# A change to a kernel

A Trainium2 kernel in Tile. Each change is traced through the code before it is run; then its result is given, and at the end why.

## The inputs

From the reference program:

~~~python
D_MODEL = 1024
BATCH = 1
SEQ = 256
DEPTH = 2
CHUNK = 64
Q_BLOCK = 128
N_GROUPS = 4
GROUP_WIDTH = D_MODEL // N_GROUPS
D_MIX = N_GROUPS * GROUP_WIDTH
HEAD_DIM = 64
N_HEADS_G = GROUP_WIDTH // HEAD_DIM
DIFF_D = HEAD_DIM // 2
Q_LORA = 256
KV_LORA = 128
QK_NOPE = 64
QK_ROPE = 32
V_HEAD = HEAD_DIM
ROPE_THETA = 10000.0
IDX_HEADS = 8
IDX_DIM = 32
TOPK_MAX = 256
BAND_CHUNKS = 8
REL_CLIP = 128
D_FF = 2816
N_EXPERTS = 8
TOP_K = 2
D_FF_EXPERT = 3584
N_DENSE = (DEPTH + 1) // 2
N_MOE = DEPTH // 2
EPS = 1e-6
IN_LAYOUT = (
    ('a_q', N_HEADS_G * 2 * DIFF_D), ('a_k', N_HEADS_G * 2 * DIFF_D), ('a_v', N_HEADS_G * 2 * DIFF_D),
    ('b_qd', Q_LORA), ('b_kvd', KV_LORA), ('b_kr', QK_ROPE),
    ('c_q', GROUP_WIDTH), ('c_k', GROUP_WIDTH), ('c_v', GROUP_WIDTH),
    ('c_qi', IDX_HEADS * IDX_DIM), ('c_ki', IDX_DIM), ('c_wi', IDX_HEADS),
    ('d_q', GROUP_WIDTH), ('d_k', GROUP_WIDTH), ('d_v', GROUP_WIDTH),
)
DEPTH_2 = 1
GRID_W = 64
CTX_LEN = 256
def setup_inputs(seed=0):
    out = dict(first_inputs(seed))
    for name, value in second_inputs(seed + 1).items():
        if name != "x":
            out[name + "_2"] = value
    return out
def setup_inputs(seed=0):
    import zlib
    import numpy as np
    out = dict(_drawn_inputs(seed))
    spreads = {}
    factors = {'diff_lambda': 3.683,
     'mla_q_norm_g': 8.0,
     'mla_kv_norm_g': 3.783,
     'band_rel_bias': 3.748,
     'norm_mix_2': 8.0,
     'norm_ffn_2': 8.0,
     'qk_conv_b_2': 200.0,
     'mlstm_norm_2': 30.576,
     'attn_sink_2': 8.0,
     'ffn_conv_b_2': 23.379}
    for name, (base, spread) in spreads.items():
        noise = np.random.default_rng([zlib.crc32(name.encode()), seed]).standard_normal(out[name].shape)
        drawn = base * np.exp(spread * noise) if base else spread * noise
        out[name] = jnp.asarray(drawn.astype(out[name].dtype))
    for name, factor in factors.items():
        out[name] = (out[name] * factor).astype(out[name].dtype)
    return out
~~~

## The kernel

This version passes the check below. Parts that the changes do not touch are left out, as marked.

~~~python
import math
from contextlib import ExitStack
import numpy as np
import concourse.bass as bass
import concourse.tile as tile
from concourse import mybir
F32 = mybir.dt.float32
F32R = mybir.dt.float32r
I32 = mybir.dt.int32
U32 = mybir.dt.uint32
BF16 = mybir.dt.bfloat16
AF = mybir.ActivationFunctionType
OP = mybir.AluOpType
AX = mybir.AxisListType
PSUM = bass.MemoryType.PSUM
P = 128
D = 1024
S = 256
KD = D // P
EPS = 1e-6
NEG = -1e30
HD = 64
D_FF = 2816
N_E = 8
F_E = 3584
CUT_PRIO = 500
# ... lines 27 to 32 stand in the diff
COLS = {}
_n = 0
for _name, _w in (("c", 8), ("c_2", 8), ("c_ctx", 8),
                  ("mixg0", 8), ("mixg1", 8), ("ffng0", 8), ("ffng1", 8), ("mixg2", 8), ("ffng2", 8),
                  ("adab0", 48), ("adab1", 48), ("adab2", 48), ("fng1", 8), ("fng2", 8),
                  ("mlag0", 3), ("mlag1", 3),
# ... lines 39 to 44 left out
for _name, _w in (("ident", 128), ("dist", 256), ("ropeb", 256), ("tri", 128), ("iota", 128)):
# ... lines 46 to 48 left out
class Kern:
    def __init__(self, ctx, tc, a, dbg=None):
        self.fillers, self.hold = [], []
        self.ctx, self.tc, self.nc, self.a, self.dbg = ctx, tc, tc.nc, a, dbg or {}
        pool = lambda name, bufs, **k: ctx.enter_context(tc.tile_pool(name=name, bufs=bufs, **k))
        self.cp = pool("consts", 1)
        self.raws = pool("raws", RAWS)
        self.sp = pool("split", 4)
        self.wk = pool("work", 2)
        self.sm = pool("small", 4)
        self.ps = pool("ps", 2, space=PSUM)
        self.b1c = ExitStack()
        self.b1 = self.b1c.enter_context(tc.tile_pool(name="b1", bufs=1))
# ... lines 62 to 65 left out
    def mm(self):
        return self.ps.tile([P, 512], F32, name="mm")
    def big(self):
        return self.ps.tile([P, 1024], F32, name="big")
    def sml(self):
        return self.ps.tile([P, 512], F32, name="sml")
    def raw(self, a, b):
        t = self.raws.tile([P, 2048], F32, name="raw")
        return t[:, :a * b].rearrange("p (a b) -> p a b", a=a)
    def load_cols(self, w, c0, c1):
        v = self.raw(8, c1 - c0)
        self.nc.sync.dma_start(v, w[:, c0:c1].rearrange("(k p) c -> p k c", p=P))
        return v
    def load_rows(self, w, r0, nk, c0=0, c1=D):
        v = self.raw(nk, c1 - c0)
        self.nc.sync.dma_start(v, w[r0:r0 + nk * P, c0:c1].rearrange("(k p) c -> p k c", p=P))
        return v
# ... lines 83 to 94 stand in the diff
        if axis == "c":
            n = min(1024 // a, b)
            for c0 in range(0, b, n):
                u = self.hilo(a, n)
                self.cut(*u, src[:, :, c0:c0 + n])
                units.append(u)
            def get(k, c0, c1):
                u = units[c0 // n]
                c = c0 // n * n
                return [t[:, k, c0 - c:c1 - c] for t in u]
        else:
            n = max(1, 1024 // b)
            for k0 in range(0, a, n):
                u = self.hilo(min(n, a - k0), b)
                self.cut(*u, src[:, k0:k0 + n, :])
                units.append(u)
            def get(k, c0, c1):
                return [t[:, k % n, c0:c1] for t in units[k // n]]
        return get
# ... lines 114 to 116 left out
    def mm3_T(self, out, w, X, c0, c1, k0=0, nk=KD, start=True, stop=True):
        xh, xl = X
        mm = self.nc.tensor.matmul
        for k in range(nk):
            wh, wl = w(k, c0, c1)
            mm(out, wh, xh[:, k0 + k, :], start=start and k == 0, stop=False)
            mm(out, wh, xl[:, k0 + k, :], start=False, stop=False)
            mm(out, wl, xh[:, k0 + k, :], start=False, stop=stop and k == nk - 1)
    def mm3_N(self, out, w, X, t0, c0, c1, k0=0, nk=KD, start=True, stop=True):
        xh, xl = X
        mm = self.nc.tensor.matmul
        for k in range(nk):
            wh, wl = w(k, c0, c1)
            mm(out, xh[:, k0 + k, t0:t0 + P], wh, start=start and k == 0, stop=False)
            mm(out, xh[:, k0 + k, t0:t0 + P], wl, start=False, stop=False)
            mm(out, xl[:, k0 + k, t0:t0 + P], wh, start=False, stop=stop and k == nk - 1)
    def rsqrt(self, m, scale):
        nc = self.nc
        n = m.shape[1]
        x = self.tiny(16)[:, :n]
        ti = self.tiny(16, I32)[:, :n]
        y = self.tiny(16)[:, :n]
        t = self.tiny(16)[:, :n]
        nc.vector.tensor_scalar(x, m, scale, EPS, op0=OP.mult, op1=OP.add)
        nc.vector.tensor_scalar(ti, x.bitcast(I32), 1, None, op0=OP.logical_shift_right)
        nc.vector.tensor_scalar(y.bitcast(I32), ti, -1.0, float(0x5F3759DF), op0=OP.mult, op1=OP.add)
        for _ in range(3):
            nc.vector.tensor_mul(t, y, y)
            nc.vector.scalar_tensor_tensor(t, t, -0.5, x, op0=OP.mult, op1=OP.mult)
            nc.vector.scalar_tensor_tensor(y, t, 1.5, y, op0=OP.add, op1=OP.mult)
        return y
    def rsqrt2(self, x):
        nc = self.nc
        ti, y, h, u = self.tiny(2, I32), self.tiny(2), self.tiny(2), self.tiny(2)
        nc.vector.tensor_scalar(ti, x.bitcast(I32), 1, None, op0=OP.logical_shift_right)
        nc.vector.tensor_scalar(y.bitcast(I32), ti, -1.0, float(0x5F3759DF), op0=OP.mult, op1=OP.add)
        nc.vector.tensor_scalar(h, x, -0.5, None, op0=OP.mult)
        for _ in range(3):
            for b in range(2):
                yb, ub = y[:, b:b + 1], u[:, b:b + 1]
                nc.vector.tensor_scalar(ub, h[:, b:b + 1], yb, yb, op0=OP.mult, op1=OP.mult)
            for b in range(2):
                yb, ub = y[:, b:b + 1], u[:, b:b + 1]
                self.rs_end = nc.vector.tensor_scalar(yb, ub, 1.5, yb, op0=OP.add, op1=OP.mult)
        return y
# ... lines 162 to 164 left out
    def prologue(self):
        nc, a, cp = self.nc, self.a, self.cp
        self.cols = cp.tile([P, N_COLS], F32, name="cols")
# ... lines 168 to 172 left out
        self.ident = self.const[:, CONST["ident"][0]:CONST["ident"][1]]
        self.tri = self.const[:, CONST["tri"][0]:CONST["tri"][1]]
        self.iota = self.const[:, CONST["iota"][0]:CONST["iota"][1]]
        self.ones = cp.tile([P, P], F32, name="ones")
        nc.vector.memset(self.ones, 1.0)
        self.zeros = cp.tile([P, P], BF16, name="zeros")
        nc.vector.memset(self.zeros, 0.0)
        self.eb = cp.tile([P, 2, 2], F32, name="eb")
        nc.vector.memset(self.eb, 0.0)
        for b in range(2):
            nc.vector.memset(self.eb[:, b, b:b + 1], 1.0)
        sc = cp.tile([P, 24], F32, name="silu_c")
        nc.scalar.activation(sc, self.cols[:, 0:24], AF.Silu)
        self.cstat = []
        for l in range(2):
            t = cp.tile([P, 8, 32], F32, name=f"cstat{l}")
# ... lines 189 to 200 left out
        self.mod = [cp.tile([P, 6, 8], F32, name=f"mod{l}") for l in range(3)]
        self.modc = cp.tile([P, 2, 8], F32, name="modc")
        self.xT = cp.tile([P, KD, S], F32, name="xT")
        self.flip(x, self.xT)
    def flip(self, x, out):
        nc = self.nc
        for q in range(2):
            pt = self.big().rearrange("p (k t) -> p k t", k=4)
            for k in range(4):
                for b in range(2):
                    d0 = (4 * q + k) * P
                    nc.tensor.transpose(pt[:, k, b * P:(b + 1) * P], x[:, b, d0:d0 + P], self.ident)
            nc.scalar.activation(out[:, 4 * q:4 * q + 4, :], pt, AF.Copy)
    def ada_row(self, l, j):
        nc, a = self.nc, self.a
        w = a["ada_w"][l] if l < 2 else a["w_ada_2"][0]
        st = self.cstat[0 if l < 2 else 1]
        ps = self.sml()
        for kk in range(2):
            v = self.load_rows(w, kk * 512, 4, j * 512, (j + 1) * 512)
            for g in range(4):
                nc.tensor.matmul(ps[32 * g:32 * g + 32, :], st[:, 4 * kk + g, :], v[:, g, :],
                                 start=kk == 0, stop=kk == 1)
        row = self.wk.tile([P, 512], F32, name="arow")
        nc.scalar.activation(row, ps, AF.Copy)
        return row
    def fill(self, n=1):
        for _ in range(n):
            if self.fillers:
                self.fillers.pop(0)()
    def fill_all(self):
        self.fill(len(self.fillers))
    def plan(self, l, parts):
        for p in parts:
            for hf in range(2):
                self.fillers.append(lambda l=l, p=p, hf=hf: self.ada_cols(l, p, hf))
    def ada_cols(self, l, part, hf):
        nc = self.nc
        n = 2 if l == 2 and part < 2 else 1
        row = self.ada_row(l, 2 * part + hf)
        pt = self.sml()
        for b in range(4):
            nc.tensor.transpose(pt[:, b * P:(b + 1) * P], row[:, b * P:(b + 1) * P], self.ident)
        pt = pt.rearrange("p (b g r) -> p b g r", b=4, g=4)
        cs = slice(hf * 4, hf * 4 + 4)
        bias = self.col(f"adab{l}", part * 8 + hf * 4, 4)
        for t in range(n):
            m = (self.mod[l], self.modc)[t][:, part, cs]
            nc.vector.tensor_reduce(m, pt[:, :, :, t], axis=AX.X, op=OP.add)
            nc.vector.tensor_add(m, m, bias)
# ... lines 251 to 284 stand in the diff
        hi, lo = self.b8(), self.b8()
        for k in range(KD):
            t = self.tk()
            nc.vector.scalar_tensor_tensor(t, x[:, k, :], sc[:, k:k + 1], RS, op0=OP.mult, op1=OP.mult)
            nc.scalar.activation(hi[:, k, :], t, AF.Identity, bias=sh[:, k:k + 1])
            nc.vector.scalar_tensor_tensor(lo[:, k, :], t, sh[:, k:k + 1], hi[:, k, :], op0=OP.add, op1=OP.subtract)
        return hi, lo
    def next_norm(self, sc, sh):
        X = []
        return X, lambda st: X.extend(self.norm_out(self.xT, self.stat_rs(st), sc, sh))
    def b8(self):
        return self.wk.tile([P, KD, S], F32R, name="b8", bufs=4)
    def tiny(self, n, dt=F32):
        return self.sm.tile([P, 16], dt, name="tiny", bufs=32)[:, :n]
    def t4(self, pool, shape):
        return pool.tile(shape, F32, name="t4", bufs=self.nb[0])
    def t2(self, pool, shape):
        return pool.tile(shape, F32, name="t2", bufs=self.nb[1])
    def t1(self, pool, shape):
        return pool.tile(shape, F32, name="t1", bufs=self.nb[2])
    def projT(self, src, X, n=256, ps=None, wide=False):
        w = self.split(src, "c")
        if wide:
            ps = self.big()
        ps = (self.mm() if ps is None else ps).rearrange("p (a t) -> p a t", a=2)[:, :, :S]
# ... lines 310 to 312 left out
    def projN(self, src, X):
        w = self.split(src, "k")
        ps = self.mm().rearrange("p (a t) -> p a t", a=2)
        for b in range(2):
            self.mm3_N(ps[:, b, :src.shape[2]], w, X, b * P, 0, src.shape[2])
        return ps
    def evac(self, pool, ps, name, scale=None, eng="act", bufs=None):
        t = self.t2(pool, [P, 2, S])
        if eng == "act":
            self.nc.scalar.activation(t, ps, AF.Copy, scale=1.0 if scale is None else scale)
        elif scale is None:
            self.nc.vector.tensor_copy(t, ps)
        else:
            self.nc.vector.tensor_scalar(t, ps, scale, None, op0=OP.mult)
        return t
    def soft_pv(self, at, src, L, nm, v, kt, b, order=(0, 2, 1, 3), scale=None):
        nc = self.nc
        nb = L // P
        s = self.tiny(4)
        e = self.t4(at, [P, 4, S])[:, :, :L]
        for j in range(4):
            nc.scalar.activation(e[:, j, :], src[:, j, :], AF.Exp, bias=nm[:, j:j + 1],
                                 scale=1.0 if scale is None else scale, accum_out=s[:, j:j + 1])
        r = self.tiny(4)
# ... lines 337 to 340 left out
        for c in range(nb):
            pt = self.sml().rearrange("p (h q) -> p h q", h=4)
            for h in range(4):
                nc.tensor.transpose(pt[:, h, :], e[:, order.index(h), c * P:(c + 1) * P], self.ident)
            nc.scalar.activation(PT[:, c], pt, AF.Copy)
        po = self.sml()[:, :S].rearrange("p (a q) -> p a q", a=2)
# ... lines 347 to 351 left out
    def qk4(self, q, k, b, L):
        pl = self.big().rearrange("p (r a s) -> p r a s", r=2, a=2)[:, :, :, :L]
        for a in range(2):
            for r in range(2):
                rows = slice(64 * r, 64 * r + 64)
# ... lines 357 to 368 left out
    def proj_c(self, at, l, X, ld):
# ... lines 370 to 373 left out
        src = kw_w[:, :, None, 0:32].to_broadcast([P, 8, 4, 32])
# ... lines 375 to 440 left out
        self.nc.vector.tensor_reduce(nm, lg, axis=AX.X, op=OP.max, negate=True)
        self.soft_pv(at, lg, L, nm, v, kt, b)
    def attn_d(self, at, l, p):
# ... lines 444 to 447 left out
        src = bass.AP(tensor=rb.tensor, offset=rb.offset + l * 4 * w, ap=[[1, P], [w, 4], [1, S]])
# ... lines 449 to 459 left out
    def attn_a(self, at, l, p):
# ... lines 461 to 464 left out
        lv = sv[:, 64:192].rearrange("p (a b c) -> p a b c", a=2, b=2)
# ... lines 466 to 468 left out
        nc.vector.tensor_reduce(d2, pr, axis=AX.X, op=OP.add)
# ... lines 470 to 476 left out
        for b in (1, 0):
# ... lines 478 to 512 left out
            sq = self.t1(at, [P, 4, 64])
# ... lines 514 to 517 left out
            rs = self.rsqrt(ms, 1.0 / 64)
# ... lines 519 to 524 left out
    def proj_b(self, at, l, X, ld):
# ... lines 526 to 536 left out
        sq = [self.t1(at, [P, S]) for _ in range(3)]
# ... lines 538 to 563 left out
    def up_b(self, at, p):
        nc = self.nc
        sq, qn, kvd, kB, uq, ukv, gq, tab = p
# ... lines 567 to 574 left out
        rs = self.rsqrt(ms, 1.0 / 128)
        sq2 = self.tiny(2)
        nc.vector.tensor_scalar(sq2, rs[:, 0:2], 96 ** -0.5, None, op0=OP.mult)
        nsq = self.tiny(2)
        nc.vector.tensor_scalar(nsq, sq2, -1.0, None, op0=OP.mult)
        pb = self.sml()
        for b in range(2):
            dg = self.t1(at, [P, P])
            nc.vector.tensor_scalar(dg, self.ident, rs[:, 2 + b:3 + b], None, op0=OP.mult)
            nc.tensor.matmul(pb[:, b * P:(b + 1) * P], self.ones, dg, start=True, stop=True)
# ... lines 585 to 587 left out
        pu = self.big().rearrange("p (h t) -> p h t", h=4)
# ... lines 589 to 591 left out
        nc.scalar.activation(qB[0:64], pu[0:64], AF.Copy)
        rt = self.t4(at, [96, 4, S])
        nc.vector.tensor_mul(qB[64:96], pu[64:96], tab[64:96, None, :].to_broadcast([32, 4, S]))
        nc.vector.tensor_mul(rt[64:96], pu[96:128], tab[96:128, None, :].to_broadcast([32, 4, S]))
        nc.vector.tensor_add(qB[64:96], qB[64:96], rt[64:96])
        pu = self.big().rearrange("p (h t) -> p h t", h=4)
        for h in range(4):
            nc.tensor.matmul(pu[0:64, h, :], ukv[:, h, 0:64], kvn, start=True, stop=True)
        nc.scalar.activation(kB[0:64], pu[0:64], AF.Copy)
        v = self.t2(at, [P, 2, S])
        pv = self.mm().rearrange("p (a t) -> p a t", a=2)
        for b in range(2):
            nc.tensor.matmul(pv[:, b, :], kvn[:, b * P:(b + 1) * P], ukv[:, :, 64:128], start=True, stop=True)
        nc.scalar.activation(v, pv, AF.Copy)
        return qB, kB, v, sq2, nsq
    def attn_b(self, at, p):
        nc = self.nc
        qB, kB, v, sq2, nsq = p
        for b in (1, 0):
            L = (b + 1) * P
            pl = self.big().rearrange("p (h s) -> p h s", h=4)[:, :, :L]
# ... lines 613 to 615 left out
            nm = self.tiny(4)
            nc.vector.tensor_reduce(nm, pl, axis=AX.X, op=OP.max)
            nc.vector.tensor_scalar(nm, nm, nsq[:, b:b + 1], None, op0=OP.mult)
            self.soft_pv(at, pl, L, nm, v, 2, b, order=(0, 1, 2, 3), scale=sq2[:, b:b + 1])
    def out_proj(self, w, X, nk, gate, then, pair=False):
        nc = self.nc
        def group(k0):
            if pair and k0 >= 4:
                v = self.raw(2, D)
# ... lines 625 to 627 left out
                return k0, self.split(v, "k"), X
            return k0, self.split(self.load_rows(w, k0 * P, 2), "k"), X
        ys = self.open_rows()
        for k0 in range(0, nk - 4, 2):
            self.rows_mm(ys, [group(k0)], False)
        self.last_rows(ys, [group(k0) for k0 in range(nk - 4, nk, 2)], gate, then)
    def open_rows(self):
        bs = [self.big() for _ in range(2)]
        ys = [t[:, i * 512:(i + 1) * 512].rearrange("p (i t) -> p i t", i=2) for t in bs for i in range(2)]
        for y in ys:
            self.nc.tensor.matmul(y, self.zeros, self.zeros[:, 0:1, None].to_broadcast([P, 2, S]),
                                  start=True, stop=False)
        return ys
    def rows_mm(self, ys, groups, stop, us=range(4)):
        for u in us:
            for i in range(2):
                c0 = (2 * u + i) * P
                for n, (k0, sp, X) in enumerate(groups):
                    self.mm3_T(ys[u][:, i, :], sp, X, c0, c0 + P, k0=k0, nk=2, start=False,
                               stop=stop and i == 1 and n == len(groups) - 1)
    def last_rows(self, ys, groups, gate, then):
        st = []
# ... lines 650 to 665 stand in the diff
        self.oT = (self.b8(), self.b8())
        self.nb = (6, 8, 8)
        with self.tc.tile_pool(name=f"at{l}", bufs=2) as at:
            def ld(c0, n=256):
                v = self.load_cols(w, c0, c0 + n)
                self.fill()
                return v
            T = lambda c, sc=None: self.evac(at, self.projT(ld(c), X), "t", scale=sc)
# ... lines 674 to 693 left out
    def ffn0(self, X, then):
        nc, a = self.nc, self.a
        w1, w3, w2 = a["ffn_w1"][0], a["ffn_w3"][0], a["ffn_w2"][0]
        def up(fp, f):
            v1 = self.load_cols(w1, f * 256, (f + 1) * 256)
            v3 = self.load_cols(w3, f * 256, (f + 1) * 256)
            v2 = self.load_rows(w2, f * 256, 2)
            self.fill()
            pa = self.projT(v1, X, wide=f == 0)
            pb = self.projT(v3, X, ps=self.sml())
            return self.act_mul(fp, pa, pb, AF.Silu), v2
        self.ffn(up, self.mod[0][:, 5, :], then)
    def ffn(self, up, gate, then):
        nf = D_FF // 256
        with self.tc.tile_pool(name="ff", bufs=2) as fp:
            prev = []
            for f in range(nf):
                prev.append(up(fp, f))
                if f == 0:
                    ys = self.open_rows()
                if len(prev) == 2 and f < nf - 1:
                    h, v = prev.pop(0)
                    self.rows_mm(ys, [(0, self.split(v, "k"), h)], False)
            self.last_rows(ys, [(0, self.split(v, "k"), h) for h, v in prev], gate, then)
    def moe_route(self, mp):
        nc, a = self.nc, self.a
        mod = self.mod[1]
        tok = lambda t: t.rearrange("p k t -> p (k t)").rearrange("p (b d) -> p b d", b=2)
        rw = mp.tile([P, KD, N_E], F32, name="router", bufs=1)
        nc.gpsimd.dma_start(rw, a["moe_router"][0].rearrange("(k p) e -> p k e", p=P))
        mx = mp.tile([P, 2, 8], F32, name="mx", bufs=1)
        ix = mp.tile([P, 2, 8], U32, name="ix", bufs=1)
        ixf = mp.tile([P, 2, 2], F32, name="ixf", bufs=1)
        oh = mp.tile([P, 2, 2, N_E], F32, name="oh", bufs=1)
# ... lines 728 to 733 stand in the diff
            sc, sh = mod[:, 4, :], mod[:, 3, :]
# ... lines 735 to 754 stand in the diff
            for b in range(2):
# ... lines 756 to 761 stand in the diff
            nc.vector.reciprocal(g[:, 2, :], g[:, 2, :])
            nc.vector.tensor_mul(g[:, 3, :], g[:, 1, :], g[:, 2, :])
            for b in range(2):
                nc.vector.tensor_scalar(comb[:, b, :], oh[:, b, 0, :], g[:, 2, b:b + 1], None, op0=OP.mult)
# ... lines 766 to 797 stand in the diff
        for b in range(2):
            for i in range(2):
                nc.vector.tensor_scalar(Sm[:, b, i, :], self.iota, pos[:, b, 2 * pair + i:2 * pair + i + 1], None,
                                        op0=OP.is_equal)
        Sf = Sm.bitcast(F32)
        n = 4 if first else 2
        XT = [[mp.tile([P, KD, P], F32R, name=n, bufs=3) for n in ("XTh", "XTl")] for _ in range(2)]
        for j, X in enumerate((Xh, Xl)):
            for k2 in range(KD // n):
                pg = (self.big() if first else self.mm()).rearrange("p (k s) -> p k s", k=n)
# ... lines 808 to 811 left out
                for i in range(2):
                    out, src = XT[i][j][:, n * k2:n * k2 + n, :], pg[:, :, i * P:(i + 1) * P]
                    if first and i == 1:
                        nc.vector.tensor_copy(out, src)
                    else:
                        nc.scalar.activation(out, src, AF.Copy)
        ST, gs = [], []
        for i in range(2):
            pt = self.sml()
            for b in range(2):
                nc.tensor.transpose(pt[:, b * P:(b + 1) * P], Sf[:, b, i, :], self.ident)
            for b in range(2):
                nc.tensor.matmul(pt[:, S:S + 1], Sf[:, b, i, :], self.comb[:, b, 2 * pair + i:2 * pair + i + 1],
                                 start=b == 0, stop=b == 1)
            st = mp.tile([P, S], F32R, name="ST", bufs=3)
            nc.vector.tensor_copy(st, pt[:, :S])
            gg = mp.tile([P, 1], F32, name="gs", bufs=4)
            nc.vector.tensor_copy(gg, pt[:, S:S + 1])
# ... lines 830 to 845 stand in the diff
                    self.exp_down(ys, nch, *prev)
                    if prev[1] == nch - 1:
# ... lines 848 to 870 stand in the diff
        nc.scalar.activation(h, ps[0], AF.Silu)
        nc.vector.tensor_mul(h, h, ps[1])
        pt = self.big()[:, :512].rearrange("p (k s) -> p k s", k=4)
        for k in range(4):
            nc.tensor.transpose(pt[:, k, :], h[:, k * P:(k + 1) * P], self.ident)
        hh = mp.tile([P, 4, P], F32R, name="hTh")
        hl = mp.tile([P, 4, P], F32R, name="hTl")
        nc.scalar.activation(hh, pt, AF.Copy)
        nc.vector.tensor_sub(hl, pt, hh)
        return hh, hl
    def exp_down(self, ys, nch, e, c, h):
        if c == 0:
            ys[e] = self.big()
        y = ys[e]
        for k in range(0, 4, 2):
            sp = self.split(self.load_rows(self.a["moe_w2"][0, e], c * 512 + k * P, 2), "k")
            for hf in range(2):
                self.mm3_N(y[:, hf * 512:(hf + 1) * 512], sp, h, 0, hf * 512, (hf + 1) * 512, k0=k, nk=2,
                           start=c == 0 and k == 0, stop=c == nch - 1 and k == 2)
    def exp_out(self, mp, y, gs):
        nc = self.nc
        yh = mp.tile([P, D], F32R, name="yh", bufs=1)
        yl = mp.tile([P, D], F32R, name="yl", bufs=1)
        for i in range(2):
            cs = slice(i * 512, (i + 1) * 512)
            nc.scalar.activation(yh[:, cs], y[:, cs], AF.Copy, scale=gs)
            nc.vector.scalar_tensor_tensor(yl[:, cs], y[:, cs], gs, yh[:, cs], op0=OP.mult, op1=OP.subtract)
        return yh, yl
    def exp_scatter(self, ST, ev, st=None):
        nc = self.nc
        for u in range(4):
            p = self.mm().rearrange("p (i t) -> p i t", i=2)
            with self.tc.manual_schedule(engines={nc.tensor.engine}):
                for i in range(2):
# ... lines 905 to 913 stand in the diff
        nc.scalar.activation(g, pa, func)
        nc.vector.tensor_mul(g, g, pb)
        hh = fp.tile([P, 2, S], F32R, name="ffh")
        hl = fp.tile([P, 2, S], F32R, name="ffl")
# ... lines 918 to 929 stand in the diff
            v = self.load_cols(w, c0, c0 + n)
            self.fill()
            return v
# ... lines 933 to 944 stand in the diff
            self.nb = (0, 2, 0)
            c2 = bp.tile([P, 3 * P + 2 * S + 2], F32, name="const2")
            nc.gpsimd.dma_start(c2, a["const2"])
            self.maskU, self.maskL, self.perm = c2[:, 0:P], c2[:, P:2 * P], c2[:, 2 * P:3 * P]
            self.cos2, self.sin2 = c2[:, 3 * P:3 * P + S], c2[:, 3 * P + S:3 * P + 2 * S]
            gbc = c2[:, 3 * P + 2 * S:3 * P + 2 * S + 1]
            sink = bp.tile([P, 8], F32, name="sink")
            nc.gpsimd.dma_start(sink, a["attn_sink_2"].to_broadcast([P, 8]))
            mg = bp.tile([P, 512], F32, name="mg")
            nc.gpsimd.dma_start(mg, a["mlstm_norm_2"].to_broadcast([P, 512]))
            gates = self.mlstm_gates(ld(2048, 16), C, X, gbc)
            h = bp.tile([P, 2, 4, P], F32, name="h")
            for i in range(2):
# ... lines 958 to 961 left out
                wv = self.split(ld(1024 + 256 * i), "k")
                for j, Y in enumerate((C, X)):
                    ps = self.mm().rearrange("p (b h d) -> p b h d", b=2, h=2)
                    for b in range(2):
                        self.mm3_N(ps[:, b], wv, Y, b * P, 0, 256)
                    for b in range(2):
                        nc.scalar.activation(v[:, 2 * j + b, :, 0:P], ps[:, b], AF.Copy)
# ... lines 969 to 972 left out
                nc.vector.tensor_mul(og, og, mg[:, None, i * 256:(i + 1) * 256].to_broadcast([P, 2, 256]))
# ... lines 974 to 976 left out
            for i in range(2):
                wq = self.raw(8, 256)
# ... lines 979 to 983 left out
            for b in range(2):
                pt = self.sml().rearrange("p (k q) -> p k q", k=4)
                for hd in range(4):
                    nc.tensor.transpose(pt[:, hd, :], h[:, b, hd, :], self.ident)
# ... lines 988 to 992 left out
    def mlstm_gates(self, wg, C, X, gbc):
# ... lines 994 to 997 left out
        for j, r in enumerate((0, 64, 32, 96)):
            self.cut(vh[:, :, r:r + 4], vl[:, :, r:r + 4], wg[:, :, 4 * j:4 * j + 4])
        ps = self.mm()
        for j, Y in enumerate((C, X)):
            self.mm3_T(ps[:, j * S:(j + 1) * S], self.pair(vh, vl), Y, 0, P)
        r0, r1 = [bp.tile([P, 4, S], F32, name="E", bufs=4).rearrange("p (a b) t -> p a (b t)", a=2)[0:64] for _ in range(2)]
        li, fr, lf, z = r0[:, 0, :], r0[:, 1, :], r1[:, 0, :], r1[:, 1, :]
        nc.vector.tensor_scalar(li, ps[0:64], gbc[0:64], None, op0=OP.add)
        gb2 = bp.tile([64, 1], F32, name="gb2")
        nc.vector.tensor_copy(gb2, gbc[64:128])
        nc.vector.tensor_scalar(fr, ps[64:128], gb2, None, op0=OP.add)
        nc.scalar.activation(lf, fr, AF.Abs)
        nc.scalar.activation(lf, lf, AF.Exp, scale=-1.0)
# ... lines 1011 to 1068 left out
    def mlstm_head(self, hd, q, k, v, gates, h):
        nc, bp = self.nc, self.bp
        cols, nM = gates
        st = self.big().rearrange("p (s t) -> p s t", s=4)
# ... lines 1073 to 1110 left out
    def mlstm_merge(self, h, og, i):
# ... lines 1112 to 1117 left out
        rs = self.rsqrt(ss, 1.0 / P)
        for n, (tb, t) in enumerate(hs):
            hv = h[:, tb, 2 * i + t, :]
# ... lines 1121 to 1135 left out
    def attn_kv(self, src, C, X):
# ... lines 1137 to 1146 left out
        for j, Y in enumerate((C, X)):
            for b in range(2):
                self.mm3_N(pv[:, 2 * j + b, :], w, Y, b * P, P, 2 * P)
        nc.scalar.activation(va, pv, AF.Copy)
        return K, va
    def attn_q(self, src, X, t0, qa):
        nc = self.nc
        ps = self.mm().rearrange("p (a t) -> p a t", a=2)
        sv = src.rearrange("p k (g i d) -> p k i g d", g=2, i=2)
        for i in range(2):
# ... lines 1157 to 1160 left out
            nc.scalar.activation(u, ps[:, i, :], AF.Copy, scale=64 ** -0.5)
            self.rope2(qa[:, t0 + i, :], u)
    def win_attn(self, b, qa, K, va, sink):
        nc, bp = self.nc, self.bp
        po = self.mm().rearrange("p (i q) -> p i q", i=4)
        sk = sink.rearrange("p (g i) -> p i g", g=2)
        for i in range(4):
            pl = self.big().rearrange("p (g s) -> p g s", g=2)
            for g in range(2):
                rows = slice(64 * g, 64 * g + 64)
# ... lines 1171 to 1173 left out
            nc.vector.tensor_add(pl[:, :, off:off + P], pl[:, :, off:off + P], mask[:, None, :].to_broadcast([P, 2, P]))
            mx = self.tiny(2)
            nc.vector.tensor_reduce(mx, pl, axis=AX.X, op=OP.max)
            nc.vector.tensor_max(mx, mx, sk[:, i, :])
            nm = self.tiny(2)
            nc.vector.tensor_scalar(nm, mx, -1.0, None, op0=OP.mult)
            es = self.tiny(2)
            nc.vector.tensor_add(es, nm, sk[:, i, :])
            nc.scalar.activation(es, es, AF.Exp)
            s = self.tiny(2)
            e = bp.tile([P, 2, 512], F32, name="E", bufs=4)
# ... lines 1185 to 1190 left out
            PT = bp.tile([P, 2, 4, P], F32, name="E", bufs=4)
            for g in range(2):
                pt = self.sml().rearrange("p (c q) -> p c q", c=4)
                for c in range(4):
                    nc.tensor.transpose(pt[:, c, :], e[:, g, c * P:(c + 1) * P], self.ident)
                nc.scalar.activation(PT[:, g], pt, AF.Copy)
# ... lines 1197 to 1201 left out
    def ffn2(self, X, then):
        nc, a = self.nc, self.a
        wu, wd = a["w_up_2"][0], a["w_down_2"][0]
        def up(fp, f):
            va = self.load_cols(wu, f * 256, (f + 1) * 256)
            vv = self.load_cols(wu, D_FF + f * 256, D_FF + (f + 1) * 256)
            v2 = self.load_rows(wd, f * 256, 2)
            pa = self.projT(va, X, wide=f == 0)
            pb = self.projT(vv, X, ps=self.sml())
# ... lines 1211 to 1214 left out
                self.conv3(u[:, i:i + 1, :], pa[:, i:i + 1, :], None, taps, self.col("fcb", t, 1))
            return self.act_mul(fp, u, pb, AF.Gelu_apprx_tanh), v2
        self.ffn(up, self.mod[2][:, 5, :], then)
    def finish(self):
        nc = self.nc
# ... lines 1220 to 1228 stand in the diff
            for b in range(2):
                pt = self.big()
                o = self.raw(2, 512)
                for i in range(2):
                    for k in range(4 * i, 4 * i + 4):
                        nc.tensor.transpose(pt[:, k * P:(k + 1) * P], xg[:, k, b * P:(b + 1) * P], self.ident)
                    src = pt[:, i * 512:(i + 1) * 512]
                    if i:
                        nc.scalar.activation(o[:, i, :], src, AF.Copy, scale=rs[:, b:b + 1])
                    else:
                        nc.vector.tensor_scalar(o[:, i, :], src, rs[:, b:b + 1], None, op0=OP.mult)
                nc.sync.dma_start(out[b], o.rearrange("p i d -> p (i d)"))
        return then
def body(tc, a, dbg=None, stop=None):
    with ExitStack() as ctx:
        k = Kern(ctx, tc, a, dbg)
        k.prologue()
        mod = lambda l, i: k.mod[l][:, i, :]
# ... lines 1247 to 1249 left out
        X = k.norm_out(k.xT, k.stats(k.xT), mod(0, 1), mod(0, 0))
        k.mix(0, X)
        X, then = k.next_norm(mod(0, 4), mod(0, 3))
        k.out_proj(a["w_out"][0], k.oT, KD, mod(0, 2), then)
        k.tap("xm0", k.xT)
        k.plan(1, (0, 1, 3, 4, 2))
        X2, then = k.next_norm(mod(1, 1), mod(1, 0))
        k.ffn0(X, then)
        k.fill_all()
        k.tap("x0", k.xT)
        k.plan(1, (5,))
        k.plan(2, (0, 1, 3, 4))
        k.mix(1, X2)
# ... lines 1263 to 1273 stand in the diff
def pack(inp):
    f = lambda n: np.asarray(inp[n])
    colv = lambda v: np.ascontiguousarray(np.asarray(v).reshape(-1, P).T)
    parts = {"c": colv(f("c")[0]), "c_2": colv(f("c_2")[0]), "c_ctx": colv(f("c_ctx_2"))}
    for l in range(2):
# ... lines 1279 to 1282 left out
    for l in range(3):
        b = f("ada_b")[l] if l < 2 else f("b_ada_2")[0]
        parts[f"adab{l}"] = np.concatenate([colv(b[j * D:(j + 1) * D]) for j in range(6)], 1)
# ... lines 1286 to 1292 left out
    put = lambda n, v: cst.__setitem__((slice(None), slice(*CONST[n])), v)
    put("ident", np.eye(P, dtype=np.float32))
# ... lines 1295 to 1302 left out
    put("tri", (t < np.arange(P)[None, :]).astype(np.float32))
# ... lines 1304 to 1310 left out
    pos = np.arange(S)
    d = np.arange(P) % 64
    coord = np.where((d < 32)[:, None], (pos // 64)[None, :], (pos % 64)[None, :]).astype(np.float32)
# ... lines 1314 to 1316 left out
    for j, r in enumerate((0, 64, 32, 96)):
# ... lines 1318 to 1323 left out
    for n in ("x", "ada_w", "ada_b", "w_ada_2", "b_ada_2", "w_in", "w_out", "mla_w_uq", "mla_w_ukv",
              "ffn_w1", "ffn_w3", "ffn_w2",
              "moe_router", "moe_w1", "moe_w3", "moe_w2", "ctx_2", "w_in_2",
# ... lines 1327 to 1329 left out
def kernel(**inputs):
# ... lines 1331 to 1337 left out
    aps["out"] = nc.dram_tensor("out_0_dram", (1, S, D), F32, kind="ExternalOutput").ap()
# ... lines 1339 to 1342 left out
~~~

## The check

Each version is built for the chip and then run in the instruction-level simulator with its race detector on. The run must end, and the outputs must be finite and agree with the reference within bounds. A version can fail by a data race, a semaphore race, a deadlock, NaN or inf, wrong values, a read of memory that it has not written, or a refusal by the build. The simulator fills memory that was never written with NaN and refuses most reads of bytes that still belong to an earlier tile. Tile gives a tile its slot at its first write; tiles of one tag take their slots in the order in which the code first writes them, while other ready work may be reordered; a deadlock over slots is found when the kernel is built.

## Change 1, to the kernel above

~~~diff
--- before.py
+++ after.py
@@ -27,6 +27,7 @@
 HOLD = 4
 NORM_PRIO = 2000
 RAWS = 8
+TK = 3
 A_Q, A_K, A_V, B_QD, B_KVD, B_KR = 0, 256, 512, 768, 1024, 1152
 C_Q, C_K, C_V, C_QI, C_KI, C_WI = 1184, 1440, 1696, 1952, 2208, 2240
 D_Q, D_K, D_V = 2248, 2504, 2760
@@ -83,12 +84,16 @@
     def hilo(self, a, b):
         return tuple(self.sp.tile([P, 1024], F32R, name=n)[:, :a * b].rearrange("p (a b) -> p a b", a=a) for n in ("hi", "lo"))
     def cut(self, hv, lv, src):
+        hold = self.hold.pop() if self.hold else ()
         with self.tc.high_priority(offset=CUT_PRIO):
-            self.nc.scalar.activation(hv, src, AF.Copy)
-            with ExitStack() as st:
-                if self.hold:
-                    st.enter_context(self.tc.issue_after(self.hold.pop().ins))
-                self.nc.vector.tensor_sub(lv, src, hv)
+            for i, out in enumerate((hv, lv)):
+                with ExitStack() as st:
+                    if hold:
+                        st.enter_context(self.tc.issue_after(hold[i].ins))
+                    if i == 0:
+                        self.nc.scalar.activation(hv, src, AF.Copy)
+                    else:
+                        self.nc.vector.tensor_sub(lv, src, hv)
     def split(self, src, axis):
         a, b = src.shape[1], src.shape[2]
         units = []
@@ -251,34 +256,32 @@
             if part in (1, 4):
                 g = self.col(("mixg" if part == 1 else "ffng") + str(l), hf * 4, 4)
                 nc.vector.scalar_tensor_tensor(m, m, 1.0, g, op0=OP.add, op1=OP.mult)
-    def stat_add(self, st, u, x):
-        nc = self.nc
-        if u == 0:
+    def stat_add(self, st, k, x):
+        nc = self.nc
+        if k == 0:
             st.append(self.sml())
-        sq = self.wk.tile([P, 2, S], F32, name="arow")
-        nc.scalar.activation(sq, x, AF.Square)
-        for i in range(2):
-            for b in range(2):
-                nc.tensor.matmul(st[0][:, 0:2], sq[:, i, b * P:(b + 1) * P], self.eb[:, b, :],
-                                 start=u == 0 and i == 0 and b == 0, stop=u == 3 and i == 1 and b == 1)
-    def stat_rs(self, st):
-        nc = self.nc
-        m = self.tiny(2)
-        nc.vector.tensor_scalar(m, st[0][:, 0:2], 1.0 / D, EPS, op0=OP.mult, op1=OP.add)
-        rs = self.rsqrt2(m)
-        dg = self.tk().rearrange("p (b t) -> p b t", b=2)
-        nc.vector.tensor_scalar(dg[:, 0, :], self.ident, rs[:, 0:1], None, op0=OP.mult)
-        nc.scalar.activation(dg[:, 1, :], self.ident, AF.Copy, scale=rs[:, 1:2])
+        sq = self.tk()
+        self.sq_end = nc.scalar.activation(sq, x, AF.Square)
+        for b in range(2):
+            nc.tensor.matmul(st[0][:, 0:2], sq[:, b * P:(b + 1) * P], self.eb[:, b, :],
+                             start=k == 0 and b == 0, stop=k == KD - 1 and b == 1)
+    def stat_m(self, st, m=None):
+        m = self.tiny(2) if m is None else m
+        self.nc.vector.tensor_scalar(m, st[0][:, 0:2], 1.0 / D, EPS, op0=OP.mult, op1=OP.add)
+        return m
+    def stat_rs(self, st, m=None):
+        nc = self.nc
+        rs = self.rsqrt2(self.stat_m(st) if m is None else m)
         RS = st[0][:, S:]
         for b in range(2):
-            nc.tensor.matmul(RS[:, b * P:(b + 1) * P], self.ones, dg[:, b, :], start=True, stop=True)
+            nc.tensor.matmul(RS[:, b * P:(b + 1) * P], rs[:, b:b + 1].to_broadcast([P, P]), self.ident, start=True, stop=True)
         return RS
     def tk(self):
-        return self.wk.tile([P, S], F32, name="tk", bufs=3)
+        return self.wk.tile([P, S], F32, name="tk", bufs=TK)
     def stats(self, x):
         st = []
-        for u in range(4):
-            self.stat_add(st, u, x[:, 2 * u:2 * u + 2, :])
+        for k in range(KD):
+            self.stat_add(st, k, x[:, k, :])
         return self.stat_rs(st)
     def norm_out(self, x, RS, sc, sh):
         nc = self.nc
@@ -650,16 +653,17 @@
         for u in range(4):
             self.rows_mm(ys, groups, True, (u,))
             with self.tc.high_priority(offset=NORM_PRIO):
-                self.gated(u, ys[u], gate)
-                self.stat_add(st, u, self.xT[:, 2 * u:2 * u + 2, :])
+                self.gated(u, ys[u], gate, st)
         with self.tc.high_priority(offset=NORM_PRIO):
             then(st)
-        self.hold = [self.rs_end] * HOLD
-    def gated(self, u, y, gate):
+        self.hold = [(self.sq_end, self.rs_end)] * HOLD
+    def gated(self, u, y, gate, st=None):
         for i in range(2):
             k = 2 * u + i
             self.nc.vector.scalar_tensor_tensor(self.xT[:, k, :], y[:, i, :], gate[:, k:k + 1], self.xT[:, k, :],
                                                 op0=OP.mult, op1=OP.add)
+            if st is not None:
+                self.stat_add(st, k, self.xT[:, k, :])
     def mix(self, l, X):
         nc, a = self.nc, self.a
         w = a["w_in"][l]
@@ -728,6 +732,9 @@
         sel = mp.tile([P, 2, N_E], F32, name="selm", bufs=1)
         g = mp.tile([P, 4, 2], F32, name="g", bufs=1)
         comb = mp.tile([P, 2, N_E], F32, name="comb", bufs=1)
+        pos = mp.tile([P, 2, N_E], F32, name="pos", bufs=1)
+        cnt = mp.tile([P, 1], F32, name="cnt", bufs=1)
+        cnti = mp.tile([P, 1], I32, name="cnti", bufs=1)
         XX = []
         def then(st):
             RS = self.stat_rs(st)
@@ -735,20 +742,12 @@
             hn = self.wk.tile([P, KD, S], F32, name="b8", bufs=4)
             XX.extend((tok(self.b8()), tok(self.b8())))
             lg = [self.mm()[:, :N_E] for _ in range(2)]
-            px = [self.big() for _ in range(2)]
             for k in range(KD):
                 t = self.tk()
                 nc.vector.scalar_tensor_tensor(t, self.xT[:, k, :], sc[:, k:k + 1], RS, op0=OP.mult, op1=OP.mult)
                 nc.scalar.activation(hn[:, k, :], t, AF.Identity, bias=sh[:, k:k + 1])
                 for b in range(2):
                     nc.tensor.matmul(lg[b], hn[:, k, b * P:(b + 1) * P], rw[:, k, :], start=k == 0, stop=k == KD - 1)
-                for b in range(2):
-                    nc.tensor.transpose(px[b][:, k * P:(k + 1) * P], hn[:, k, b * P:(b + 1) * P], self.ident)
-                if k % 4 == 3:
-                    cs = slice((k - 3) * P, (k + 1) * P)
-                    for b in range(2):
-                        nc.scalar.activation(XX[0][:, b, cs], px[b][:, cs], AF.Copy)
-                        nc.vector.tensor_sub(XX[1][:, b, cs], px[b][:, cs], XX[0][:, b, cs])
             for b in range(2):
                 nc.vector.max_with_indices(mx[:, b, :], ix[:, b, :], lg[b])
             nc.vector.tensor_copy(ixf, ix[:, :, 0:2])
@@ -756,6 +755,24 @@
                 for j in range(2):
                     nc.vector.tensor_scalar(oh[:, b, j, :], self.iota[:, :N_E], ixf[:, b, j:j + 1], None, op0=OP.is_equal)
             nc.vector.tensor_add(sel, oh[:, :, 0, :], oh[:, :, 1, :])
+            pp = self.mm()[:, :24].rearrange("p (b e) -> p b e", b=3)
+            nc.tensor.matmul(pp[:, 0, :], self.tri, sel[:, 0, :], start=True, stop=True)
+            nc.tensor.matmul(pp[:, 1, :], self.ones, sel[:, 0, :], start=True, stop=False)
+            nc.tensor.matmul(pp[:, 1, :], self.tri, sel[:, 1, :], start=False, stop=True)
+            nc.tensor.matmul(pp[:, 2, :], self.ones, sel[:, 0, :], start=True, stop=False)
+            nc.tensor.matmul(pp[:, 2, :], self.ones, sel[:, 1, :], start=False, stop=True)
+            nc.vector.tensor_reduce(cnt, pp[:, 2, :], axis=AX.X, op=OP.max)
+            nc.vector.tensor_copy(cnti, cnt)
+            nc.vector.tensor_scalar(pos, sel, -1024.0, 1024.0, op0=OP.mult, op1=OP.add)
+            nc.vector.tensor_add(pos, pos, pp[:, 0:2, :])
+            for b in range(2):
+                px = self.big()
+                for i in range(2):
+                    cs = slice(i * 512, (i + 1) * 512)
+                    for k in range(4 * i, 4 * i + 4):
+                        nc.tensor.transpose(px[:, k * P:(k + 1) * P], hn[:, k, b * P:(b + 1) * P], self.ident)
+                    nc.scalar.activation(XX[0][:, b, cs], px[:, cs], AF.Copy)
+                    nc.vector.tensor_sub(XX[1][:, b, cs], px[:, cs], XX[0][:, b, cs])
             nc.vector.tensor_sub(g[:, 0, :], mx[:, :, 1], mx[:, :, 0])
             nc.scalar.activation(g[:, 1, :], g[:, 0, :], AF.Exp)
             nc.vector.tensor_scalar(g[:, 2, :], g[:, 1, :], 1.0, None, op0=OP.add)
@@ -766,32 +783,21 @@
                 nc.vector.scalar_tensor_tensor(comb[:, b, :], oh[:, b, 1, :], g[:, 3, b:b + 1], comb[:, b, :],
                                                op0=OP.mult, op1=OP.add)
         self.comb = comb
-        return (XX, sel), then
+        return (XX, pos, cnti), then
     def moe(self, mp, routed, during):
-        nc, a = self.nc, self.a
-        (Xh, Xl), sel = routed
-        with self.tc.high_priority(offset=NORM_PRIO):
-            pp = self.mm()[:, :24].rearrange("p (b e) -> p b e", b=3)
-            nc.tensor.matmul(pp[:, 0, :], self.tri, sel[:, 0, :], start=True, stop=True)
-            nc.tensor.matmul(pp[:, 1, :], self.ones, sel[:, 0, :], start=True, stop=False)
-            nc.tensor.matmul(pp[:, 1, :], self.tri, sel[:, 1, :], start=False, stop=True)
-            nc.tensor.matmul(pp[:, 2, :], self.ones, sel[:, 0, :], start=True, stop=False)
-            nc.tensor.matmul(pp[:, 2, :], self.ones, sel[:, 1, :], start=False, stop=True)
-            pos = mp.tile([P, 2, N_E], F32, name="pos", bufs=1)
-            nc.vector.tensor_scalar(pos, sel, -1024.0, 1024.0, op0=OP.mult, op1=OP.add)
-            nc.vector.tensor_add(pos, pos, pp[:, 0:2, :])
-            cnt = mp.tile([P, 1], F32, name="cnt", bufs=1)
-            nc.vector.tensor_reduce(cnt, pp[:, 2, :], axis=AX.X, op=OP.max)
-            cnti = mp.tile([P, 1], I32, name="cnti", bufs=1)
-            nc.vector.tensor_copy(cnti, cnt)
-        half = N_E // 2
-        self.experts(mp, Xh, Xl, pos, 0, half)
+        nc = self.nc
+        (Xh, Xl), pos, cnti = routed
+        m = self.cp.tile([P, 2], F32, name="m1")
+        self.stat_m(self.experts(mp, Xh, Xl, pos, during), m)
+        self.hold = []
         n = nc.values_load(cnti[0:1, 0:1], min_val=0, max_val=S)
         with self.tc.If(n > P):
             pos2 = mp.tile([P, 2, N_E], F32, name="pos2", bufs=1)
             nc.vector.tensor_scalar(pos2, pos, -float(P), None, op0=OP.add)
-            self.experts(mp, Xh, Xl, pos2, 0, N_E)
-        return self.experts(mp, Xh, Xl, pos, half, N_E, during)
+            self.stat_m(self.experts(mp, Xh, Xl, pos2), m)
+        return m
+    def up_rows(self, e, c, j, hf):
+        return self.a["moe_w3" if j else "moe_w1"][0, e], hf * 512, 4, c * 512, (c + 1) * 512
     def moe_gather(self, mp, Xh, Xl, pos, pair, first=False):
         nc = self.nc
         Sm = mp.tile([P, 2, 2, P], F32R, name="S", bufs=1)
@@ -830,16 +836,16 @@
             ST.append(st)
             gs.append(gg)
         return XT, ST, gs
-    def experts(self, mp, Xh, Xl, pos, e0, e1, during=None):
+    def experts(self, mp, Xh, Xl, pos, during=()):
         nch = F_E // 512
         G, ys, todo = {}, {}, []
         def gather(pair):
             XT, ST, gs = self.moe_gather(mp, Xh, Xl, pos, pair, pair == 0)
             for i in range(2):
                 G[2 * pair + i] = XT[i], ST[i], gs[i]
-        gather(e0 // 2)
+        gather(0)
         prev = None
-        for e in range(e0, e1):
+        for e in range(N_E):
             for c in range(nch):
                 h = self.exp_up(mp, e, c, G[e][0])
                 if prev is not None:
@@ -848,23 +854,23 @@
                         todo.append((G[prev[0]][1], self.exp_out(mp, ys.pop(prev[0]), G[prev[0]][2])))
                 if c == 1 and todo:
                     self.exp_scatter(*todo.pop())
-                if c == 3 and e % 2 == 1 and e < e1 - 1:
+                if c == 3 and e % 2 == 1 and e < N_E - 1:
                     gather((e + 1) // 2)
-                if c == 3 and e == e1 - 2 and during:
-                    during()
+                if c == 3 and e >= N_E - 3 and during:
+                    during.pop(0)()
                 prev = e, c, h
         self.exp_down(ys, nch, *prev)
-        st = [] if during else None
+        st = []
         with self.tc.high_priority(offset=NORM_PRIO):
             self.exp_scatter(G[prev[0]][1], self.exp_out(mp, ys.pop(prev[0]), G[prev[0]][2]), st)
         return st
     def exp_up(self, mp, e, c, XT):
         nc, a = self.nc, self.a
         ps = []
-        for j, w in enumerate((a["moe_w1"][0, e], a["moe_w3"][0, e])):
+        for j in range(2):
             p = self.sml() if j else self.mm()
             for hf in range(2):
-                sp = self.split(self.load_rows(w, hf * 512, 4, c * 512, (c + 1) * 512), "k")
+                sp = self.split(self.load_rows(*self.up_rows(e, c, j, hf)), "k")
                 self.mm3_N(p, sp, XT, 0, 0, 512, k0=4 * hf, nk=4, start=hf == 0, stop=hf == 1)
             ps.append(p)
         h = mp.tile([P, 512], F32, name="h")
@@ -905,9 +911,7 @@
                     cs = slice((2 * u + i) * P, (2 * u + i + 1) * P)
                     for n, y in enumerate(ev):
                         nc.tensor.matmul(p[:, i, :], y[:, cs], ST, start=n == 0, stop=n == 1)
-            self.gated(u, p, self.mod[1][:, 5, :])
-            if st is not None:
-                self.stat_add(st, u, self.xT[:, 2 * u:2 * u + 2, :])
+            self.gated(u, p, self.mod[1][:, 5, :], st)
     def act_mul(self, fp, pa, pb, func):
         nc = self.nc
         g = fp.tile([P, 2, S], F32, name="ffg")
@@ -918,12 +922,14 @@
         nc.scalar.activation(hh, g, AF.Copy)
         nc.vector.tensor_sub(hl, g, hh)
         return hh, hl
+    def ctx_load(self):
+        self.ctx2 = self.raw(2, D)
+        self.nc.sync.dma_start(self.ctx2, self.a["ctx_2"].rearrange("o (b p) d -> p (o b) d", p=P))
     def ctx_norm(self):
-        x, xT = self.raw(2, D), self.raw(8, S)
-        self.nc.sync.dma_start(x, self.a["ctx_2"].rearrange("o (b p) d -> p (o b) d", p=P))
-        self.flip(x, xT)
+        xT = self.raw(8, S)
+        self.flip(self.ctx2, xT)
         self.C = self.norm_out(xT, self.stats(xT), self.modc[:, 1, :], self.modc[:, 0, :])
-    def mix2(self, st):
+    def mix2(self, m):
         nc, a = self.nc, self.a
         w = a["w_in_2"][0]
         def ld(c0, n=256):
@@ -933,12 +939,11 @@
         mod = self.mod[2]
         C = self.C
         with self.tc.high_priority(offset=NORM_PRIO):
-            RS = self.stat_rs(st)
+            RS = self.stat_rs([self.sml()], m)
             st, g = [], self.col("fng1")
             for k in range(KD):
                 nc.vector.scalar_tensor_tensor(self.xT[:, k, :], self.xT[:, k, :], g[:, k:k + 1], RS, op0=OP.mult, op1=OP.mult)
-                if k % 2:
-                    self.stat_add(st, k // 2, self.xT[:, k - 1:k + 1, :])
+                self.stat_add(st, k, self.xT[:, k, :])
             X = self.norm_out(self.xT, self.stat_rs(st), mod[:, 1, :], mod[:, 0, :])
         with self.tc.tile_pool(name="b2", bufs=1) as bp:
             self.bp = bp
@@ -1220,9 +1225,7 @@
         out = self.a["out"].rearrange("o (b p) d -> b p (o d)", p=P)
         g = self.col("fng2")
         def then(st):
-            m = self.tiny(2)
-            nc.vector.tensor_scalar(m, st[0][:, 0:2], 1.0 / D, EPS, op0=OP.mult, op1=OP.add)
-            rs = self.rsqrt2(m)
+            rs = self.rsqrt2(self.stat_m(st))
             xg = self.raw(8, S)
             for k in range(KD):
                 nc.scalar.activation(xg[:, k, :], self.xT[:, k, :], AF.Copy, scale=g[:, k:k + 1])
@@ -1263,11 +1266,11 @@
         with tc.tile_pool(name="moe", bufs=2) as mp:
             routed, then = k.moe_route(mp)
             k.out_proj(a["w_out"][1], k.oT, KD, mod(1, 2), then)
-            st = k.moe(mp, routed, k.ctx_norm)
+            m = k.moe(mp, routed, [k.ctx_load, k.ctx_norm])
         k.b1c.close()
         k.tap("x1", k.xT)
         k.plan(2, (2, 5))
-        k.mix2(st)
+        k.mix2(m)
         X, then = k.next_norm(mod(2, 4), mod(2, 3))
         k.out_proj(a["w_out_2"][0], k.oT, KD, mod(2, 2), then, pair=True)
         k.ffn2(X, k.finish())
~~~

### Trace

1. Hunks in order.
   - `TK = 3` is new.
   - `cut` pops one pair and puts both its ACT copy and its DVE subtract under `issue_after`.
   - `stat_add` works per k, on a `tk` tile instead of `arow`, and records `sq_end`.
   - `stat_m` is split out of `stat_rs`, and the row broadcast becomes, for each `b`, one matmul with a broadcast stationary operand.
   - `tk` uses `TK`, and `stats` loops over 8 k.
   - `gated` calls `stat_add`, and `hold` holds pairs.
   - `moe_route` now makes `pos`, `cnt` and `cnti`, and moves the transposes behind the routing.
   - `moe` runs all eight experts and then the `If`. A const tile `m1` carries the mean.
   - `experts` loses e0/e1, and `during` becomes a list.
   - `ctx_load` is split from `ctx_norm`, and `mix2` takes `m`.
   - `finish` uses `stat_m`, and `body` passes the new values.

2. Can `hold` form a cycle in `cut`? `self.hold = [(self.sq_end, self.rs_end)] * HOLD` runs after `then(st)`. Both instructions are therefore traced before any cut that pops the pair. `sq_end` is the Square for k=7, an ACT instruction, and the edge goes to the ACT copy. `rs_end` is a DVE instruction, and the edge goes to the DVE subtract. Each edge points forward in trace order. The Square depends on `rows_mm`, whose raws and hi/lo units are written earlier in code, so the held cuts take later slots and cannot starve it. The names exist: `rs_end` is set in `rsqrt2`, which every printed `then` reaches.

3. Can a held edge cross into the `If`? The first `exp_up` makes four `load_rows` of [P,4,512]. Each is cut in units of `1024 // 512` = 2 rows, giving 8 cuts. Four pairs are drained there, and `self.hold = []` stands before the `If` as well.

4. `stat_add` arithmetic. At k=0, b=0, start is true and eb[:,0,:]=[1,0] writes both columns. At k=0, b=1, [0,1] adds. k=3 adds without start. k=7, b=1 stops. That is 16 matmuls over 8 times 128 features, the same sum as before. `tk()` is [P,256] and x is [P,256]. The slices `b*128:(b+1)*128` fit.

5. Can three `tk` slots lock? Each sq is freed by two matmuls into the stat bank, whose tile was allocated at k=0. Neither needs a later `tk`. In `norm_out`, each t is freed by its ACT and DVE readers. The chain always drains forward.

6. Is the broadcast matmul right? `rs[:, b:b+1].to_broadcast([P, P])` is stationary with lhsT[k,m]=rs[k]. The product with ident gives out[m,n]=rs[n], the per-token row wanted on all partitions. Both operands are fp32 in SBUF from partition 0. The column step is zero. The Trainium skill on TensorE limits the column step only as a condition for fast weight load, which fp32 does not use, and zero lies inside that range anyway. Every other product is zero times a finite rs.

7. `RS = st[0][:, S:]` shares the bank with the sums. Per the skill's PSUM page, first_mm clears bits over the bank and leaves data. The sums are finished by then, and both halves of RS are single-matmul groups, so lost bits cost nothing. In `mix2`, `stat_rs([self.sml()], m)` never touches columns 0:2 because `stat_m` is skipped when m is given. Only written columns 256 to 511 are read.

8. Routing. `lg` holds both `mm` slots, and `pp = self.mm()` is first written by matmuls that need `sel`. `sel` needs both max reads, and those free the `lg` tiles. No cycle arises. In `pp`, group 0 is a single matmul, group 1 closes before group 2 opens, and the order is that of the removed block. `pos`, `cnt` and `cnti` are written in `then`, which `out_proj` calls before `moe` reads them. `pos` is 1024 plus a rank for unselected experts, so no iota value matches.

9. `px`: for each b one `big` takes eight transposes of `hn`, four to a bank, and each half is evacuated by ACT and then DVE. The two out_proj `big` tiles are already drained by `gated`. The DVE subtract has one PSUM input and one SBUF input. `hn` lives longer, so b8 holds `hn` plus the two XX once oT is dead, with four slots available.

10. Run `experts`. gather(0) comes first. The gathers at e=1, 3, 5 with c=3 fetch pairs 1, 2, 3. At e=3, XT of expert 3 stays live and two more come, filling the three slots. ST[2] has gone at e=3, c=1 by `exp_scatter(*todo.pop())`, so ST also holds three. At e=7, c=1, expert 6 is scattered. Expert 7 goes last, with `st`, so the statistics see the final xT.

11. `during`: e=5, c=3 pops `ctx_load`, e=6, c=3 pops `ctx_norm`, and at e=7 the list is empty and false. The conditional call passes `()`. Neither is run twice.

12. Does `ctx2` strangle the raws? It is loaded at e=5, c=3 and transposed at e=6, c=3, about 42 raws later, with eight slots. A strict ring would need its slot back before its reader. Tile allocates from a free pool, and release follows the last accessor, so the other seven slots keep cycling. Each chunk's raws are freed by cuts that need nothing from ctx. When `ctx_norm` takes one more raw, six still cycle. The flip needs a `big`: ys[6] holds one and the other cycles through two rounds.

13. b8 at `ctx_norm`: XX must survive until the `If`'s gathers, which takes two slots. C takes two, and `hn` is dead. No b8 is asked for inside the `If`. In `mix2`, X needs two more, and XX ends with the `If`. Four suffice.

14. The `If`: `m` is written before it by `self.stat_m(self.experts(mp, Xh, Xl, pos, during), m)` and, if taken, rewritten after the second pass. Both passes write xT completely before their own sums, and pos2 gives negative values to tokens already served. The stat bank is read inside the block that wrote it, so only `m1` and xT cross the edge. `m1` lives in `consts`, which outlasts `mp`. `x.bitcast(I32)` on a whole tile has the same form as `Sm.bitcast(F32)`.

15. Remaining pieces. `up_rows` returns five values matching `load_rows(w, r0, nk, c0, c1)`. w1 is chosen for j=0 and w3 for j=1, so h is still silu(w1) times w3. `finish` gets the same mean. `gated` without st serves the other scatters. Space grows only by the tiny `m1`. `pos`, `cnt` and `cnti` just move inside `mp`.

16. Weighing. No fault was met on the printed lines. The riskiest access is the long-held `ctx2` raw, closed by the free-pool slot allocation with release on the last accessor. Second is the zero-step stationary operand, closed by the product in step 6. The forecast is a pass, with some doubt kept for slots and scheduling around the `If`.

Verdict before the run: it passes the check (chance of passing: 82 in 100).

### Result

The version passed the check.

## Why change 1 passed

A near version deadlocked:

~~~text
DeadlockException: Deadlock detected!
Tile raw_6785 (needed by I-6710, BassTileConditionalBlock from kernel.py::792) is waiting for a slot of tag 'raw' (without tag= or offset=, a tile's tag is its name) of pool 'raws' (bufs=8); only 6 of that tag's slots are held (by raw_6684, raw_6686, raw_6688, raw_6690, raw_6692, raw_6694), but this control-flow block can't start until as many are free as its body uses.
If the tiles on a line above must be live at the same time, raise bufs= for their tag or give some of them another tag.
  line 1347, in kernel: with tile.TileContext(nc) as tc:
~~~

From that version to this one (the hunks that bear on the fault; 5 others are left out):

~~~diff
--- before.py
+++ after.py
@@ -28,5 +28,4 @@
 NORM_PRIO = 2000
 RAWS = 8
-AHEAD = 6
 TK = 3
 A_Q, A_K, A_V, B_QD, B_KVD, B_KR = 0, 256, 512, 768, 1024, 1152
@@ -787,16 +788,13 @@
         nc = self.nc
         (Xh, Xl), pos, cnti = routed
-        self.ahead = [self.load_rows(*self.up_rows(0, *c)) for c in self.up_order()[:AHEAD]]
+        m = self.cp.tile([P, 2], F32, name="m1")
+        self.stat_m(self.experts(mp, Xh, Xl, pos, during), m)
         self.hold = []
         n = nc.values_load(cnti[0:1, 0:1], min_val=0, max_val=S)
         with self.tc.If(n > P):
-            keep, self.ahead = self.ahead, []
             pos2 = mp.tile([P, 2, N_E], F32, name="pos2", bufs=1)
             nc.vector.tensor_scalar(pos2, pos, -float(P), None, op0=OP.add)
-            self.experts(mp, Xh, Xl, pos2)
-            self.ahead = keep
-        return self.experts(mp, Xh, Xl, pos, during)
-    def up_order(self):
-        return [(c, j, hf) for c in range(F_E // 512) for j in range(2) for hf in range(2)]
+            self.stat_m(self.experts(mp, Xh, Xl, pos2), m)
+        return m
     def up_rows(self, e, c, j, hf):
         return self.a["moe_w3" if j else "moe_w1"][0, e], hf * 512, 4, c * 512, (c + 1) * 512
@@ -873,6 +871,5 @@
             p = self.sml() if j else self.mm()
             for hf in range(2):
-                v = self.ahead.pop(0) if self.ahead else self.load_rows(*self.up_rows(e, c, j, hf))
-                sp = self.split(v, "k")
+                sp = self.split(self.load_rows(*self.up_rows(e, c, j, hf)), "k")
                 self.mm3_N(p, sp, XT, 0, 0, 512, k0=4 * hf, nk=4, start=hf == 0, stop=hf == 1)
             ps.append(p)
~~~

The riskiest place is the conditional block `with self.tc.If(n > P):`. By the near version's message, such a block "can't start until as many are free as its body uses", so any `raw` tile held across it and not used in its body counts against it. The body runs `experts`, which loads far more than eight raws, so it can use all eight slots, and the message shows that the two left free were too few.

The near version filled `self.ahead` with `[:AHEAD]`, six raws, before the `If`. It put them aside inside with `keep, self.ahead = self.ahead, []` and read them only in the `experts` call after it. Six slots were therefore held, their readers stood behind the block, and the block waited for those slots: a cycle, found at build time.

This version loads nothing ahead. `self.stat_m(self.experts(mp, Xh, Xl, pos, during), m)` runs the complete first pass before the `If`. Each `load_rows` in `exp_up` goes straight to `split`, and `ctx2` and the context `xT` are read within `ctx_norm`, called at e=6. Every raw taken before the block thus has its last reader before it, and all eight can come free.

The statistics cross the block in `m1`, a tile of `consts`, and not in a PSUM `sml` tile. That keeps the same kind of wait away from `sml`; no run shows that case.

The trace in hindsight. The forecast was right, but no step tested the rule that decides: this block needs the `raw` slots that its body uses free at entry. Step 14 came closest with "only `m1` and xT cross the edge", said of the statistics; `pos`, XX and `comb` also cross it, though none is a `raw`. Step 12 weighed `ctx2` inside the first pass and never asked whether a raw is held at the `If`.

Step 10 stands: its gathers, its three live `XT` and its three live `ST` agree with the code. Step 14 is wrong in "Both passes write xT completely before their own sums": `gated` calls `stat_add` for each k right after that slice's last write, while later slices are still to be written, and that order is enough.

Step 12 rested partly on a guess about slot choice. The pass settles its doubt at the build, and the zero-step operand in the simulator, not on a chip.

To carry over. When work moves across a Tile conditional block, check, for each tag of which its body takes tiles, that the tiles taken before the block, not used in its body and used after it leave as many slots as the body uses.
